# A change to a kernel

A Trainium2 kernel in raw Bass. Each change is traced through the code before it is run; then its result is given, and at the end why.

## The inputs

From the reference program:

~~~python
D_MODEL = 1024
BATCH = 1
SEQ = 512
DEPTH = 2
N_A_LAYERS = DEPTH // 2
N_B_LAYERS = DEPTH - N_A_LAYERS
MLSTM_HEADS = 8
MLSTM_QK_DIM = D_MODEL // 2 // MLSTM_HEADS
MLSTM_V_DIM = D_MODEL // MLSTM_HEADS
MLSTM_CHUNK = 64
MLSTM_SPLITS = [MLSTM_HEADS * MLSTM_QK_DIM, MLSTM_HEADS * MLSTM_QK_DIM, MLSTM_HEADS * MLSTM_V_DIM,
                MLSTM_HEADS * MLSTM_V_DIM, MLSTM_HEADS, MLSTM_HEADS]
MLSTM_IN = sum(MLSTM_SPLITS)
FOX_HEADS = 16
FOX_HEAD_DIM = D_MODEL // FOX_HEADS
FOX_BLOCK = 128
D_FF = 2816
CONV_WIDTH = 3
EPS = 1e-6
GRID_W = 64
CTX_LEN = 256
CHUNK = 128
A_GROUPS = 4
A_W = D_MODEL // 2
A_GROUP_DIM = A_W // A_GROUPS
B_HEAD_DIM = 64
B_W = D_MODEL // 2
B_HEADS = B_W // B_HEAD_DIM
WIN_H = 8
WIN_W = 16
MIX_IN = 2 * A_W + 3 * B_W
MIX_OUT = A_W + B_W
CONV_K = 31
CONV_W = D_MODEL
FFN = 4 * D_MODEL
N_EVEN = (DEPTH + 1) // 2
N_ODD = DEPTH // 2
NEG = -1e30
_drawn_inputs = setup_inputs
def setup_inputs(seed=0):
    out = dict(first_inputs(seed))
    for name, value in second_inputs(seed + 1).items():
        if name != "x":
            out[name + "_2"] = value
    return out
def setup_inputs(seed=0):
    import zlib
    import numpy as np
    out = dict(_drawn_inputs(seed))
    spreads = {}
    factors = {'ctx_2': 7.063,
     'c_ctx_2': 3.069,
     'norm_g_2': 3.366,
     'ln_v_g_2': 8.0,
     'b_sp_2': 7.914,
     'rpb_2': 64.0,
     'b_pw1_2': 35.934,
     'b_dw_2': 26.412,
     'ln_c_g_2': 41.724,
     'ln_c_b_2': 64.0,
     'b_pw2_2': 64.0}
    for name, (base, spread) in spreads.items():
        noise = np.random.default_rng([zlib.crc32(name.encode()), seed]).standard_normal(out[name].shape)
        drawn = base * np.exp(spread * noise) if base else spread * noise
        out[name] = __import__('jax').numpy.asarray(drawn.astype(out[name].dtype))
    for name, factor in factors.items():
        out[name] = (out[name] * factor).astype(out[name].dtype)
    return out
~~~

## The kernel

This version passes the check below. Parts that the changes do not touch are left out, as marked.

~~~python
from contextlib import ExitStack
import concourse.bass as bass
from concourse import mybir
ALU = mybir.AluOpType
ACT = mybir.ActivationFunctionType
AX = mybir.AxisListType
F32 = mybir.dt.float32
F32R = mybir.dt.float32r
P = 128
T = 512
TB = T // P
D = 1024
DT = D // P
CTX = 256
EPS = 1e-6
LN_EXP = "natural_log_exp_and_others"
# ... lines 17 to 21 left out
KC = 4
GC = 256
# ... lines 24 to 26 left out
V_TAPS = CONV_K - PE_TAPS
def ds(a, n):
    return bass.ds(a, n)
# ... lines 30 to 35 left out
ROW = {}
# ... lines 37 to 42 left out
def vector_dmas():
# ... lines 44 to 48 left out
            m = min(count - n, P - r % P)
            found.append((name, n, r, m))
            n += m
# ... lines 52 to 57 stand in the diff
    stages = [(name, 1, 8) for name in MIX_STAGES] + [("m_out", 4, 8)]
    def ffn1(layer):
        for part, n in enumerate((8, 8, 6)):
            stages.append((f"f{layer}_up{part}", n, 8))
            stages.append((f"f{layer}_down{part}", 4, n))
    def ffn2(layer):
        for part in range(4):
# ... lines 65 to 71 stand in the diff
    ffn2(0)
    stages.extend([("p_1", 8, 8), ("p_2", 4, 8)])
    ffn2(1)
    plan, c, g = {}, 0, 0
    for name, n, k in stages:
        plan[name] = dict(name=name, groups=n, ktiles=k, chunk=c, group=g)
# ... lines 78 to 80 left out
FILLS = ["pre0", "mlstm", "ffn0", "kv", "pre1", "fox", "ffn1", "ctx", "even", "mix", "mlp0", "odd", "conf", "mlp1"]
FILL = {name: 8 * i for i, name in enumerate(FILLS)}
# ... lines 83 to 88 left out
def build(nc, a, out, consts):
    plan, chunks = linear_plan()
    with ExitStack() as ctx:
        arena = ctx.enter_context(nc.sbuf_tensor("arena", [P, 212736 // 4], F32))
        origin = 16512
        def at(name, offset, shape, dt=F32):
            return nc.alloc_sbuf_tensor_at(name, shape, dt, offset=origin + offset)
        def sem(name):
            return ctx.enter_context(nc.semaphore(name))
        K = 1024
        X = at("X", 0, [P, DT, T])
        Y = at("Y", 16 * K, [P, DT, T])
        H_hi = at("H_hi", 32 * K, [P, DT, T], F32R)
        H_lo = at("H_lo", 48 * K, [P, DT, T], F32R)
# ... lines 103 to 110 left out
        VT = at("VT", 184 * K + 512, [P, VBLOCKS * P])
        S = at("S", 188 * K, [P, 4, T])
        SQ = at("SQ", 196 * K, [P, 2, T])
        Dg = at("Dg", 200 * K, [P, TB, P])
        root = Dg[:].rearrange("p b n -> p (b n)")
        o = [202 * K]
        def small(name, shape, dt=F32):
            n = 4
            for s in shape[1:]:
                n *= s
            t = at(name, o[0], shape, dt)
            o[0] += -(-n // 32) * 32
            return t
        ident = small("ident", [P, P])
        mask_ts = small("mask_ts", [P, P])
        mask_st = small("mask_st", [P, P])
# ... lines 127 to 133 stand in the diff
        n3 = small("n3", [P, 8, 4])
        mx = small("mx", [P, 4, 4])
        rsum = small("rsum", [P, 4, 4])
        cs = small("cs", [P, 16])
        mods = [small(f"mod{layer}", [P, 48]) for layer in range(2)]
        cmod = small("cmod", [P, 16])
# ... lines 140 to 146 left out
        tok = small("tok", [P, 48])
# ... lines 148 to 157 left out
        o_tm = at("o_tm", 16 * K, [P, TB, D])
        mL = at("mL", 188 * K, [P, 2, 1280])
        mN = at("mN", 198 * K, [P, T])
        xK = at("xK", 112 * K, [P, DT, T])
        xV = at("xV", 128 * K, [P, TB, D])
# ... lines 163 to 171 stand in the diff
        g_tm = at("g_tm", 24 * K, [P, TB, 512])
        nK = at("nK", 112 * K, [P, 4, T])
        nV = at("nV", 120 * K, [P, TB, 512])
# ... lines 175 to 185 left out
        G = ctx.enter_context(nc.psum_tensor("G", [P, 4, 512], F32))
        M = ctx.enter_context(nc.psum_tensor("M", [P, 4, 512], F32))
# ... lines 188 to 190 left out
        chunk_used = sem("chunk_used")
        pair_read = [sem(f"pair_read{p}") for p in range(2)]
        h_ready = sem("h_ready")
        h_hi = sem("h_hi")
        h_lo = sem("h_lo")
# ... lines 196 to 207 left out
        mod_s = sem("mod_s")
# ... lines 209 to 225 left out
        hid_l = sem("hid_l")
        row_a = sem("row_a")
        row_d = sem("row_d")
# ... lines 229 to 235 stand in the diff
            sem(k) for k in ("rp_dma tb_t tb_r tb_b tb_mm tb_e ctx_dma ct_t ct_c wsp_dma sg_t sg_w sg_dg sg_bc sg_b "
# ... lines 237 to 244 stand in the diff
        vt = lambda name, t: VT[:, ROW[name] + t:ROW[name] + t + 1]
        def group_of(name, g):
            return plan[name]["group"] + g
        def wait_read(eng, name, g):
            n = group_of(name, g)
            eng.wait_ge(pair_read[n % 2], n // 2 + 1)
        def wait_all_read(eng, name):
            last = plan[name]["groups"] - 1
            wait_read(eng, name, last - 1)
            wait_read(eng, name, last)
        first_use = lambda name, g: group_of(name, g) // 2
        used_after = lambda name: 4 + 2 * group_of(name, plan[name]["groups"])
        ident4 = ident[:].unsqueeze(1).to_broadcast([P, TB, P])
        def h_ready_wait(eng, name, t):
            eng.wait_ge(h_ready, READY[name] + t + 1)
        def fill_act(act, name, ready, shift, after, n=T, after_upper=None, tiles=range(DT)):
            if after:
                act.wait_ge(chunk_used, after)
            for t in tiles:
                if t == KC and after_upper:
                    act.wait_ge(chunk_used, after_upper)
                h_ready_wait(act, name, t)
# ... lines 267 to 270 left out
                ins.then_inc(h_hi, 1)
        def fill_dve(dve, name, produce, shift, after, n=T, after_upper=None):
            def low(t):
                if t == KC and after_upper:
                    dve.wait_ge(chunk_used, after_upper)
                dve.wait_ge(h_hi, FILL[name] + t + 1)
# ... lines 277 to 291 left out
        def split_act(act, name, ready, src):
            for t in range(DT):
                ready(t)
                act.activation(H_hi[:, t, :], src[:, t, :], ACT.Copy).then_inc(h_hi, 1)
        def split_dve(dve, name, src):
            for t in range(DT):
                dve.wait_ge(h_hi, FILL[name] + t + 1)
                dve.tensor_tensor(H_lo[:, t, :], src[:, t, :], H_hi[:, t, :], ALU.subtract).then_inc(h_lo, 1)
# ... lines 300 to 339 left out
        def pre_dve(dve, name, src, gain, shift, after, blocks=TB):
# ... lines 341 to 368 left out
        def group_steps(eng, name, split, evacuate, spare=None):
# ... lines 370 to 381 left out
        def groups(eng, name, split, evacuate, spare=None):
            finish(group_steps(eng, name, split, evacuate, spare))
        def two(tile, g):
            return tile[:, ds(g * 2, 2), :]
# ... lines 386 to 427 left out
        def ffn1_dve(dve, link, layer, spare=None):
# ... lines 429 to 473 left out
        MOD_UNITS = [(layer, block, quarter) for layer in range(2) for block in range(12) for quarter in range(4)]
# ... lines 475 to 482 left out
        def modulation_steps(dve, link, layer):
            first = 48 * layer
            for n in range(first, first + 48):
                _, block, quarter = MOD_UNITS[n]
                sums = [(0, mod_acc)] + ([(8, ctx_acc)] if layer == 0 and block < 4 else [])
                cols = slice(block * 512, block * 512 + 512)
# ... lines 489 to 491 left out
                for i, (vec, acc) in enumerate(sums):
                    if i:
                        yield
                    for kk in range(2):
# ... lines 496 to 499 left out
                        else:
                            one = dve.scalar_tensor_tensor(acc[:, cols], w, c, acc[:, cols], ALU.mult, ALU.add)
# ... lines 502 to 504 left out
                        one.then_inc(mod_used, 1)
                yield
# ... lines 507 to 513 stand in the diff
            pool.wait_ge(setup_p, 3)
            for c in (0, 32):
                pool.dma_start(rp[:, c:c + 31], a["rpb_2"].rearrange("a h r c -> (a h r) c")).then_inc(rp_dma, 16)
# ... lines 517 to 520 left out
            pool.wait_ge(h_lo, FILL["even"] + 8)
# ... lines 522 to 524 left out
        def mod_columns(pe, layer, first, end):
            if first == 0:
                pe.wait_ge(mod_used, 48 * layer + 48)
            for j in range(first, end):
                src = mod_acc[:, j * P:j * P + P] if j < 48 else ctx_acc[:, (j - 48) * P:(j - 48) * P + P]
                mm = pe.matmul(M[:, 3, j:j + 1], src, ones[:, 0:1], start=(j == 0), stop=(j >= 47),
                               skip_group_check=True)
            if (layer, end) in ((0, 64), (1, 16), (1, 48)):
                mm.then_inc(mod_s, 1)
        def mod_first(dve, link, layer):
            dve.wait_ge(mod_s, layer + 1)
# ... lines 536 to 544 left out
        def mod_rest(dve, link, layer):
            dve.wait_ge(mod_s, 2 * layer + 1)
# ... lines 547 to 555 left out
        HP = 64
# ... lines 557 to 574 left out
            def row(h):
                if h:
                    pe.wait_ge(ml["p"], 4 * h - 1)
                pe.matmul(M[:, 0, :], ident[0:8, h:h + 1].to_broadcast([8, P]), root[0:8, :], start=True,
                          stop=True).then_inc(ml["bc"], 1)
# ... lines 580 to 595 left out
            def turn(t, bank):
                pe.wait_ge(ml["y"], t + 1)
                for b in range(TB):
                    mm = pe.transpose(bank[:, b * P:b * P + P], o_tm[:, b, t * P:t * P + P], ident[:])
                mm.then_inc(ml["t"], 1)
# ... lines 601 to 614 left out
            def woven():
                for name in MIX_WOVEN:
                    yield from linear_units(name, H_hi, H_lo, mode[name[2]], need=h0)
# ... lines 618 to 657 left out
                    def out(i, p, _):
                        act.activation(two(mQ, g), G[:, 2 * p:2 * p + 2, :], ACT.Copy,
                                       scale=0.125).then_inc(pair_read[p], 1)
                elif name[2] == "k":
                    def out(i, p, _):
                        act.activation(two(mK, g), G[:, 2 * p:2 * p + 2, :], ACT.Copy).then_inc(pair_read[p], 1)
                elif name[2] == "v":
                    def out(i, p, _):
                        if g == 0:
                            act.wait_ge(row_t, 1)
                        act.activation(mV[:, :, 2 * g:2 * g + 2, 0:P],
                                       tokens_out(p).rearrange("p b (h n) -> p b h n", h=2),
                                       ACT.Copy).then_inc(pair_read[p], 1)
                else:
                    def out(i, p, _):
                        act.activation(o_tm[:, :, g * GC:g * GC + GC], tokens_out(p),
                                       ACT.Sigmoid).then_inc(pair_read[p], 1)
                        if g:
                            act.preload_act_table_set(LN_EXP)
# ... lines 677 to 717 left out
            def woven():
                for name in MIX_WOVEN:
                    yield from evacuations(name)
# ... lines 721 to 739 left out
        def turned(t):
            return G[:, t % 4, :] if t < 6 else M[:, t - 6, :]
# ... lines 742 to 751 left out
        def mlstm_dve(dve, link, spare):
# ... lines 753 to 775 left out
            def masked(h):
                dve.wait_ge(ml["bc"], h + 1)
                if h:
                    dve.wait_ge(ml["e"], 4 * h)
                dve.tensor_tensor(mN[:].rearrange("p (b n) -> p b n", b=4),
                                  mask_st[:].unsqueeze(1).to_broadcast([P, TB, P]),
                                  M[:, 0, :].rearrange("p (b n) -> p b n", b=4), ALU.subtract).then_inc(ml["n1"], 1)
# ... lines 783 to 789 left out
            def denominators(h):
# ... lines 791 to 799 left out
                dve.scalar_tensor_tensor(n2[:, h, :], n1[:, h, :], EPS * P, stat[:, h, 0:4], ALU.mult,
                                         ALU.add).then_inc(ml["z"], 1)
            def output(h):
                dve.wait_ge(ml["f"], 2 * h + 2)
                wait_read(dve, f"m_o{h // 2}", 0)
                for b in range(TB):
                    y = o_tm[:, b, h * P:h * P + P]
                    one = dve.scalar_tensor_tensor(y, M[:, 2 + b // 2, (b % 2) * (P + 1):(b % 2) * (P + 1) + P],
                                                   n3[:, h, b:b + 1], y, ALU.mult, ALU.mult)
                one.then_inc(ml["y"], 1)
            def woven():
                for name in MIX_WOVEN:
                    yield from lows(name)
            work = woven()
            for h in range(8):
# ... lines 815 to 825 left out
                if h < 7:
                    next(work)
                output(h)
                if h < 4:
# ... lines 830 to 839 stand in the diff
        def skewed(pairs, body, tail):
            for i in range(pairs):
                body(i, i == 0, i == pairs - 1)
            tail()
        def soft_pe(pe, c):
            d, ctx_keys = c["d"], c is near
            def scores(h, e, b):
                hs = slice(HP * e, HP * e + HP)
# ... lines 848 to 858 left out
            def turn(h, b):
                pe.wait_ge(d["pt"], h * 4 + (b + (2 if ctx_keys else 1)))
                pe.wait_ge(d["p"], h * 4 + (b + 1))
                for s in range(6 if ctx_keys else b + 1):
                    bank = 2 + s // 4 if ctx_keys else 2 + b % 2
                    mm = pe.transpose(M[:, bank, (s % 4) * P:(s % 4) * P + P], c["Lg"][:, b, s * P:s * P + P],
                                      ident[:])
                mm.then_inc(d["t"], 1)
            def values(h, e):
                pe.wait_ge(d["pt"], h * 4 + 6)
# ... lines 869 to 875 left out
                mm.then_inc(d["o"], 1)
            def row(h):
                pe.wait_ge(d["n0"], h + 1)
                pe.wait_ge(d["dg"], h + 1)
                pe.matmul(M[:, 1, :], ones[:], Dg[:].rearrange("p b n -> p (b n)"), start=True,
                          stop=True).then_inc(d["bc"], 1)
# ... lines 882 to 935 left out
            def row(h, e):
                act.wait_ge(d["bc"], h + 2)
                act.activation(c["N0"][:, e, :], M[:, 1, :], ACT.Copy).then_inc(d["n0"], 1)
# ... lines 939 to 955 left out
        def soft_dve(dve, link, c, keys_queries, values_in, out_tile, first_tile):
# ... lines 957 to 972 left out
                        link(dve.tensor_tensor_reduce(lg[:, b, 0:n], G[:, b, 0:n], c["N0"][:, e, 0:n], -1.0, least,
                                                      ALU.add, ALU.min, mx[:, b, 0:1]))
                        dve.memset(tok[:, 36 + b:37 + b], 0.0)
                        least = mx[:, b, 0:1]
                    one = dve.tensor_tensor_reduce(lg[:, b, n:n + P], G[:, b, n:n + P], c["N1"][:, e, n:n + P], -1.0,
                                                   least, ALU.add, ALU.min, mx[:, b, 1:2])
                one.then_inc(d["m"], 1)
            def scaled(h, b):
                dve.wait_ge(d["e"], h * 4 + (b + 3))
                n = T + CTX if ctx_keys else (b + 1) * P
                if ctx_keys:
                    link(dve.tensor_scalar(rsum[:, b, 0:1], rsum[:, b, 0:1], rsum[:, b, 1:2], None, ALU.add))
                link(dve.reciprocal(rsum[:, b, 2:3], rsum[:, b, 0:1]))
                dve.tensor_scalar(lg[:, b, 0:n], lg[:, b, 0:n], rsum[:, b, 2:3], None, ALU.mult).then_inc(d["p"], 1)
# ... lines 987 to 990 left out
            def masked(h, e):
                dve.wait_ge(d["n0"], h + 2)
                link(dve.tensor_tensor(c["N1"][:, e, :].rearrange("p (b n) -> p b n", b=4),
                                       c["N0"][:, e, :].rearrange("p (b n) -> p b n", b=4),
                                       mask_ts[:].unsqueeze(1).to_broadcast([P, TB, P]), ALU.add))
            def biases(h):
                link(dve.tensor_copy(tb_head[:], tbias[:, ds(h, 1)].rearrange("p a x k -> p (a x k)")))
            def output(h, e, i):
                dve.wait_ge(d["o"], h + 3)
                out_tile(e, i).then_inc(d["y"], 1)
            def body(i, first, last):
                for e in range(2):
                    h = i * 2 + e
                    for b in range(TB):
# ... lines 1005 to 1016 left out
                        if b == 3 and e == 1 and not last:
                            dve.wait_ge(d["s"], i * 8 + 8)
                            keys_queries(i + 1).then_inc(d["stg"], 1)
                        if b == 3 and not (first and e == 0):
                            output(h + (-1), 1 - e, i if e else i + (-1))
                        if b == 3 and e == 0:
                            dve.wait_ge(d["o"], i * 2 + 2)
                            values_in(i).then_inc(d["stv"], 1)
# ... lines 1025 to 1031 left out
            else:
                diagonal(0)
            keys_queries(0).then_inc(d["stg"], 1)
# ... lines 1035 to 1083 stand in the diff
            load_stage("c_v", cols(w_in, 2048))
            load_stage("n_u", cols(w_in, 0))
            load_stage("n_g", cols(w_in, 512))
            load_stage("n_q", cols(w_in, 1024))
            load_stage("n_k", cols(w_in, 1536))
# ... lines 1089 to 1100 left out
            sp.dma_start(out_v, x_tm[:]).then_inc(done, 16)
            sp.wait_ge(done, 16)
        def bias_rows_pe(pe):
            pe.wait_ge(rp_dma, 32)
            pe.transpose(M[0:64, 2, 0:120], rp[:], ident[0:120, 0:120]).then_inc(tb_t, 1)
        def bias_pe(pe):
            pe.wait_ge(tb_r, 2)
            wait_all_read(pe, "c_v")
            for i in range(0, 2):
                for q in range(2):
                    pe.wait_ge(sel_dma[q], i * 16 + 16)
                    for r in range(4):
                        pe.wait_ge(tb_e, i * 8 + (4 * q + r + 1))
                        for k in range(4):
                            mm = pe.matmul(G[:, r, k * 112:k * 112 + 112],
# ... lines 1116 to 1118 left out
                        if r < 3:
                            mm.then_inc(tb_b, 1)
# ... lines 1121 to 1188 left out
            def keys_queries(i):
                for dst, src in ((Kt[:, 0:T], nK), (Kt[:, T:T + CTX], cK), (near["Qp"], nQ)):
                    one = dve.tensor_copy(dst, src[:, ds(i, 1), :].rearrange("p a n -> p (a n)"))
                return one
            def values_in(i):
                dve.tensor_copy(near["Vp"][:, 0:T].rearrange("p (b n) -> p b n", b=4), nV[:, :, ds(i * P, P)])
                return dve.tensor_copy(near["Vp"][:, T:T + CTX].rearrange("p (b n) -> p b n", b=2),
                                       cV[:, :, ds(i * P, P)])
            def out_tile(e, i):
                return dve.tensor_copy(Y[HP * e:HP * e + HP, ds(i + 4, 1), :].rearrange("p a n -> p (a n)"),
                                       M[0:HP, 0, :])
# ... lines 1200 to 1202 left out
        def add_to_x(dve, name, mod, first, behind=None, spare=None):
# ... lines 1204 to 1342 left out
        def plain(act, name, dst, src=None, func=ACT.Copy, scale=1.0, then=None):
            def evacuate(i, p, g):
                s = src(p) if src else G[:, 2 * p:2 * p + 2, :]
                act.activation(dst(g), s, func, scale=scale).then_inc(pair_read[p], 1)
                if then:
                    then(i, p, g)
            groups(act, name, split_hi, evacuate)
# ... lines 1350 to 1399 left out
            def low(t):
                dve.wait_ge(h_hi, FILL["conf"] + t + 1)
                dve.tensor_tensor(H_lo[:, t, :], Y[:, t, :], H_hi[:, t, :], ALU.subtract).then_inc(h_lo, 1)
# ... lines 1403 to 1421 left out
        def _(sp):
# ... lines 1423 to 1430 left out
            def load_chunk(src, j, n=KC):
# ... lines 1432 to 1435 left out
                else:
                    sp.dma_start(dst, src).then_inc(raw_landed[j], 32)
# ... lines 1438 to 1446 left out
            def cols(w, first):
                wv = w.rearrange("(k p) n -> p k n", p=P)
                return lambda g: wv[:, :, ds(g * GC + first, GC)]
            def pairs(w, first, half):
# ... lines 1451 to 1468 left out
            def ffn1(layer):
                for part, n in enumerate((8, 8, 6)):
                    load_stage(f"f{layer}_up{part}", pairs(a["ffn_w_up"][layer], 8 * P * part, FF1))
                    down = a["ffn_w_down"][layer][8 * P * part:8 * P * part + n * P, :]
                    load_stage(f"f{layer}_down{part}", cols(down, 0))
# ... lines 1474 to 1481 stand in the diff
        @block.gpsimd
        def _(pool):
            pool.memset(v_rows[:], 0.0).then_inc(setup_p, 1)
            pool.memset(ones[:], 1.0).then_inc(chunk_used, 4)
# ... lines 1486 to 1488 left out
            pool.wait_ge(chunk_used, used_after("s0_down3"))
# ... lines 1490 to 1497 left out
        def _(pe):
            def linear_units(name, hi, lo, mode="F", need=None, n=T, behind=None):
                st = plan[name]
                for g in range(st["groups"]):
                    gg = group_of(name, g)
                    p = gg % 2
                    if first_use(name, g):
                        pe.wait_ge(pair_read[p], first_use(name, g))
# ... lines 1506 to 1546 left out
            def linear(name, hi, lo, mode="F", need=None, n=T, behind=None):
                finish(linear_units(name, hi, lo, mode, need, n, behind))
            def from_h(fill):
                return lambda t: pe.wait_ge(h_lo, FILL[fill] + t + 1)
# ... lines 1551 to 1592 left out
            for t in range(DT):
# ... lines 1594 to 1597 left out
                mm.then_inc(setup_t, 1)
# ... lines 1599 to 1601 left out
            def ctx_turns(g, p):
                pe.wait_ge(ctx_dma, 16)
                for t in (2 * g, 2 * g + 1):
                    if t >= 2:
                        pe.wait_ge(ct_c, t - 1)
                    for b in range(2):
                        mm = pe.transpose(M[:, 2 + t % 2, b * P:b * P + P], ctx_tm[:, b, t * P:t * P + P], ident[:])
                    mm.then_inc(ct_t, 1)
# ... lines 1610 to 1612 left out
            def ffn1(layer):
                base = HIDDEN[f"f{layer}"]
                for part in range(3):
                    summed = set()
                    def need(t):
# ... lines 1618 to 1620 left out
                        pe.wait_ge(h_lo, FILL[f"ffn{layer}"] + t + 1)
                    linear(f"f{layer}_up{part}", H_hi, H_lo, need=need,
                           behind=ctx_squares if layer == 1 and part == 2 else None)
                    behind = (None, ctx_turns if layer == 1 else None, squares_behind(f"fpost{layer}"))[part]
                    linear(f"f{layer}_down{part}", hid_hi, hid_lo,
                           need=lambda t, part=part: pe.wait_ge(hid_l, base + 8 * part + t + 2), behind=behind)
            ffn1(0)
            mod_columns(pe, 0, 0, 20)
            norm("kv", between=lambda t: mod_columns(pe, 0, 20 + 3 * t, 23 + 3 * t))
            mod_columns(pe, 0, 44, 64)
            linear("kv_v", H_hi, H_lo, "T", need=from_h("kv"))
# ... lines 1632 to 1642 stand in the diff
        def _(act):
            act.wait_ge(c_dma, 80)
            act.wait_ge(lo_done, 4)
            act.wait_ge(setup_t, 1)
            act.activation(VT[:], G[:, 0:2, :].rearrange("p a n -> p (a n)")[:, 0:VBLOCKS * P],
                           ACT.Copy).then_inc(setup_c, 1)
            act.wait_ge(setup_c, 1)
            act.activation(cs[:], VT[:, ROW["c_2"]:ROW["c_2"] + 16], ACT.Sigmoid).then_inc(cs_ready, 1)
# ... lines 1651 to 1654 left out
            norm_act(act, "pre0", X, lambda t: act.wait_ge(x_ready, t + 1))
# ... lines 1656 to 1665 left out
            norm_act(act, "kv", X, x_from("fpost0"))
            act.wait_ge(g_zero, 1)
            act.dma_start(gate_w[1][0][:], a["kv_w"].rearrange("(k p) n -> p k n", p=P)[:, :, 2048:2064],
                          allow_slow_non_contiguous=True).then_inc(g_dma, 16)
# ... lines 1670 to 1681 stand in the diff
            unscaled_act(act, "ffn1", "post1", 1, used_after("x_out"))
            ffn1_act(act, 1)
            norm_act(act, "fpost1", None, None)
            second_act(act)
        @block.vector
        def _(dve):
            link = Chain(dve, chain_d)
            for n, (s, v) in enumerate(TOKENS):
                dve.memset(tok[:, 8 + n:9 + n], 0.0).then_inc(s, v)
            dve.wait_ge(c_dma, 80)
            for t in range(DT):
                dve.wait_ge(setup_t, t + 2)
                dve.tensor_copy(X[:, t, :], M[:, 2 + t % 2, :]).then_inc(x_ready, 1)
# ... lines 1695 to 1712 left out
            residual_dve(dve, "fpost0", lambda t: vt("norm_ffn_post", t))
            dve.wait_ge(x_ready, RESIDS["fpost0"] + 8)
            dve.memset(tok[:, 6:7], 0.0).then_inc(g_zero, 1)
            pre_dve(dve, "kv", X, lambda t: vt("kv_norm", t), None, used_after("f0_up2"))
            gate_weights_dve(dve, 1)
# ... lines 1718 to 1729 stand in the diff
                         lambda t: unscaled_dve(dve, "ffn1", 1, t - 2) if t >= 2 else None)
            unscaled_dve(dve, "ffn1", 1, 6)
            unscaled_dve(dve, "ffn1", 1, 7)
            ffn1_dve(dve, link, 1)
            lows = group_steps(dve, "c_k", split_lo, None)
# ... lines 1735 to 1738 left out
def finish(steps):
    for _ in steps:
        pass
class Chain:
# ... lines 1743 to 1751 left out
    def wait(self, behind):
        self.engine.wait_ge(self.semaphore, self.n - behind)
# ... lines 1754 to 1787 left out
~~~

## The check

Each version is built for the chip and then run in the instruction-level simulator with its race detector on. The run must end, and the outputs must be finite and agree with the reference within bounds. A version can fail by a data race, a semaphore race, a deadlock, NaN or inf, wrong values, a read of memory that it has not written, or a refusal by the build. The simulator fills memory that was never written with NaN and refuses most reads of bytes that still belong to an earlier tile.

## Change 1, to the kernel above

~~~diff
--- before.py
+++ after.py
@@ -52,6 +52,8 @@
     return found
 VECTOR_DMAS = len(vector_dmas())
 MIX_STAGES = ["m_q0", "m_k0", "m_v0", "m_o0", "m_v1", "m_o1", "m_q1", "m_k1", "m_v2", "m_o2", "m_v3", "m_o3"]
+FOX_STAGES = ["x_q0", "x_g0", "x_q1", "x_g1", "x_q2", "x_g2", "x_q3", "x_g3"]
+FOX_HEADS = 16
 MIX_FIRST, MIX_WOVEN = MIX_STAGES[:6], MIX_STAGES[6:]
 WOVEN_UNITS = [4, 4, 4, 4, 3, 3, 2, 0]
 def linear_plan():
@@ -65,7 +67,7 @@
             stages.append((f"s{layer}_up{part}", 4, 8))
             stages.append((f"s{layer}_down{part}", 4, 8))
     ffn1(0)
-    stages.extend([("kv_v", 4, 8), ("kv_k", 4, 8), ("x_q", 4, 8), ("x_g", 4, 8), ("x_out", 4, 8)])
+    stages.extend([("kv_v", 4, 8), ("kv_k", 4, 8)] + [(name, 1, 8) for name in FOX_STAGES] + [("x_out", 4, 8)])
     ffn1(1)
     stages.extend([("c_k", 2, 8), ("c_v", 2, 8), ("n_u", 2, 8), ("n_g", 2, 8), ("n_q", 2, 8), ("n_k", 2, 8),
                    ("n_v", 2, 8), ("n_out", 4, 8)])
@@ -127,7 +129,7 @@
         ones = small("ones", [P, P])
         eps = small("eps", [P, 1])
         gates_T = small("gates_T", [P, 3, TB, 8])
-        c_T = small("c_T", [P, TB, 16])
+        sel_x = small("sel_x", [16, 16], F32R)
         stat = small("stat", [P, 8, 8])
         n1 = small("n1", [P, 8, 4])
         n2 = small("n2", [P, 8, 4])
@@ -163,9 +165,12 @@
         xQ = at("xQ", 144 * K, [P, DT, T])
         att = at("att", 32 * K, [P, 8192])
         N0 = att[:, 2304:2816]
-        rows = att[:, 0:8192].rearrange("p (j n) -> p j n", n=T)
-        xPT0 = at("xPT0", 160 * K, [P, TB, T])
-        xPT1 = at("xPT1", 168 * K, [P, TB, T])
+        rows = at("rows", 144 * K, [P, 8, T])
+        xPT = [at(f"xPT{e}", (160 + 8 * e) * K, [P, TB, T]) for e in range(2)]
+        xN0 = at("xN0", 176 * K + 128, [P, 2, T])
+        xN1 = at("xN1", 180 * K + 128, [P, 2, T])
+        xL = at("xL", 188 * K, [P, TB, T])
+        x_row = at("x_row", 196 * K, [16, 2, T], F32R)
         ctx_tm = at("ctx_tm", 144 * K, [P, 2, D])
         ct = at("ct", 152 * K, [P, DT, CTX])
         ct_sq = at("ct_sq", 160 * K, [P, 2, CTX])
@@ -229,7 +234,7 @@
         row_t = sem("row_t")
         row_c = sem("row_c")
         ml = {k: sem(f"ml_{k}") for k in ("bc", "n1", "e", "s", "p", "num", "den", "ss", "z", "f", "y", "t")}
-        fx = {k: sem(f"fx_{k}") for k in ("stg", "dg", "bc", "n0", "s", "m", "e", "p", "t", "pt", "o", "y", "stv")}
+        fx = {k: sem(f"fx_{k}") for k in ("bc", "n0", "s", "m", "e", "p", "t", "pt", "o", "y")}
         na = {k: sem(f"na_{k}") for k in ("stg", "stv", "s", "m", "e", "p", "t", "pt", "o", "y")}
         (rp_dma, tb_t, tb_r, tb_b, tb_mm, tb_e, ctx_dma, ct_t, ct_c, wsp_dma, sg_t, sg_w, sg_dg, sg_bc, sg_b, sg_v,
          sg_r, sg_n, sg_m, glu_a, cv_d, cv_s, cv_m, cv_t, cv_y, cv_w, cv_pe, cv_v, fin_t, fin_m, fin_c) = [
@@ -237,8 +242,7 @@
                              "sg_v sg_r sg_n sg_m glu_a cv_d cv_s cv_m cv_t cv_y cv_w cv_pe cv_v fin_t fin_m "
                              "fin_c").split()]
         TOKENS = [(hid_l, 1), (tb_mm, 2), (tb_e, 4), (cv_pe, 2), (cv_d, 2)]
-        TOKENS += [(fx[k], 1) for k in ("n0", "bc")]
-        for d in (fx, na):
+        for d in (na,):
             TOKENS += [(d["t"], 4), (d["m"], 4), (d["pt"], 2), (d["e"], 2), (d["o"], 2), (d["y"], 1)]
         done = sem("done")
         block = ctx.enter_context(nc.Block())
@@ -507,7 +511,7 @@
         def pool_mod(pool):
             pool.wait_ge(h_lo, FILL["pre0"] + 8)
             mod_loads(pool, 0, 48)
-            pool.wait_ge(fx["y"], 17)
+            pool.wait_ge(fx["y"], FOX_HEADS)
             pool.dma_start(ctx_tm[:], a["ctx_2"].rearrange("a (b p) d -> p (a b) d", p=P)).then_inc(ctx_dma, 16)
             pool.wait_ge(chunk_used, used_after("f1_down2"))
             pool.memset(rp[:], NEG).then_inc(setup_p, 1)
@@ -830,10 +834,6 @@
                     next(work)
             finish(work)
             low_turned(dve, range(6, 8))
-        fox = dict(d=fx, pairs=8, Kp=att[:, 0:512], Qp=att[:, 512:1024],
-                   Vp=att[:, 1024:1536], N0=att[:, 1536:2560].rearrange("p (e n) -> p e n", e=2),
-                   N1=att[:, 2560:3584].rearrange("p (e n) -> p e n", e=2),
-                   Lg=att[:, 3584:5632].rearrange("p (q n) -> p q n", q=4), PT=(xPT0, xPT1))
         near = dict(d=na, pairs=4, Kp=att[:, 0:768], Qp=att[:, 768:1280], Vp=att[:, 1280:2048],
                     Lg=att[:, 2048:5120].rearrange("p (q n) -> p q n", q=4),
                     PT=(att[:, 5120:8192].rearrange("p (s n) -> p s n", s=6), nPT1))
@@ -1035,49 +1035,275 @@
             if not ctx_keys:
                 masked(0, 0)
             skewed(c["pairs"], body, tail)
-        def fox_pe(pe):
-            pe.wait_ge(row_c, 4)
-            for b in range(TB):
-                mm = pe.transpose(M[:, 3, b * 16:b * 16 + 16], rows[0:16, 4, b * P:b * P + P], ident[0:16, 0:16])
-            mm.then_inc(row_t, 1)
-            wait_all_read(pe, "x_g")
-            soft_pe(pe, fox)
+        def units_by(h, b):
+            return 2 + sum(1 for k in range(26) if (k // 2, 2 * (k % 2)) <= (h, b)) if (h, b) >= (0, 0) else 2
+        def evacuated_by(h, b, each):
+            done = units_by(*divmod(4 * h + b, 4))
+            return sum((done >= 4 * m + 2) + (each - 1) * (done >= 4 * m + 4) for m in range(7))
+        def fox_pe(pe, linear, linear_units, from_h, squares_behind):
+            def scores(h, b):
+                n, hs = 4 * h + b, slice(HP * (h % 2), HP * (h % 2) + HP)
+                if b == 0 and h % 4 == 0:
+                    wait_read(pe, f"x_q{h // 4}", 0)
+                if n >= 2:
+                    pe.wait_ge(fx["m"], n - 1)
+                pe.matmul(M[:, b % 2, 0:(b + 1) * P], xQ[hs, h // 2, b * P:b * P + P], xK[hs, h // 2, 0:(b + 1) * P],
+                          start=True, stop=True).then_inc(fx["s"], 1)
+            def turn(h, b):
+                n = 4 * h + b
+                if n:
+                    pe.wait_ge(fx["pt"], n)
+                pe.wait_ge(fx["p"], n + 1)
+                for s in range(b + 1):
+                    mm = pe.transpose(M[:, 2, s * P:s * P + P], xL[:, b, s * P:s * P + P], ident[:])
+                mm.then_inc(fx["t"], 1)
+            def values(h):
+                pe.wait_ge(fx["pt"], 4 * h + 4)
+                pe.wait_ge(fx["n0"], min(h + 3, FOX_HEADS))
+                if h:
+                    pe.wait_ge(fx["y"], h)
+                for s in range(TB):
+                    mm = pe.matmul(M[0:HP, 3, s * P:T], xV[:, s, HP * h:HP * h + HP], xPT[h % 2][:, s, s * P:T],
+                                   start=(s == 0), stop=(s == TB - 1), skip_group_check=True)
+                mm.then_inc(fx["o"], 1)
+            def row(h):
+                if h == 0:
+                    pe.wait_ge(row_c, 5)
+                elif h >= 3:
+                    pe.wait_ge(fx["y"], h - 2)
+                if h:
+                    pe.wait_ge(fx["n0"], h)
+                chosen = sel_x[:, h:h + 1].to_broadcast([16, P])
+                for part in range(2):
+                    mm = pe.matmul(M[:, 3, :], chosen, x_row[:, part, :], start=(part == 0), stop=(part == 1))
+                mm.then_inc(fx["bc"], 1)
+            linear("kv_k", H_hi, H_lo, need=from_h("kv"))
+            row(0)
+            linear("x_q0", H_hi, H_lo, need=from_h("pre1"))
+            def woven():
+                for name in FOX_STAGES[1:]:
+                    yield from linear_units(name, H_hi, H_lo, need=from_h("pre1"))
+            work = woven()
+            next(work)
+            wait_all_read(pe, "kv_k")
+            scores(0, 0)
+            next(work)
+            outs = linear_units("x_out", H_hi, H_lo, need=from_h("fox"), behind=squares_behind("post1"))
+            for h in range(FOX_HEADS):
+                for b in range(TB):
+                    if b < 3:
+                        scores(h, b + 1)
+                    elif h < FOX_HEADS - 1:
+                        scores(h + 1, 0)
+                    if b % 2 == 0 and h < 13:
+                        next(work)
+                    if (h, b) in ((14, 2), (15, 0), (15, 2)):
+                        next(outs)
+                    if b == 1 and h < FOX_HEADS - 1:
+                        row(h + 1)
+                    if b == 3:
+                        turn(h, 0)
+                        if h:
+                            values(h - 1)
+                    elif h:
+                        turn(h - 1, b + 1)
+                if h == 12:
+                    finish(work)
+            for b in range(1, TB):
+                turn(FOX_HEADS - 1, b)
+            values(FOX_HEADS - 1)
+            finish(outs)
         def fox_act(act):
+            def keys_out(i, p, g):
+                act.activation(two(xK, g), G[:, 2 * p:2 * p + 2, :], ACT.Copy).then_inc(pair_read[p], 1)
+            def high(t):
+                h_ready_wait(act, "pre1", t)
+                act.activation(H_hi[:, t, :], S[:, t % 4, :], ACT.Copy).then_inc(h_hi, 1)
+            def evacuations(name):
+                g = int(name[3])
+                if name[2] == "q":
+                    def out(i, p, _):
+                        if g == 0:
+                            act.wait_ge(row_c, 5)
+                        act.activation(two(xQ, g), G[:, 2 * p:2 * p + 2, :], ACT.Copy,
+                                       scale=0.125).then_inc(pair_read[p], 1)
+                else:
+                    def out(i, p, _):
+                        act.activation(two(Y, g), G[:, 2 * p:2 * p + 2, :], ACT.Sigmoid).then_inc(pair_read[p], 1)
+                        act.preload_act_table_set(LN_EXP)
+                return group_steps(act, name, split_hi, out)
+            act.wait_ge(mod_s, 1)
+            keys = group_steps(act, "kv_k", split_hi, keys_out)
+            next(keys)
             act.wait_ge(g_mm, 2)
-            act.wait_ge(chunk_used, used_after("x_g"))
-            act.wait_ge(h_lo, FILL["pre1"] + 8)
             act.activation(rows[0:16, 1, :], M[0:16, 2, :], ACT.Identity, bias=b_x[:, 0:1]).then_inc(row_a, 1)
+            next(keys)
+            next(keys)
             act.wait_ge(row_d, 2)
             act.activation(rows[0:16, 2, :], rows[0:16, 2, :], ACT.Exp).then_inc(row_a, 1)
             act.wait_ge(row_a, 6)
-            act.activation(rows[0:16, 9, :], rows[0:16, 2, :], ACT.Ln, bias=1.0).then_inc(row_a, 1)
-            act.wait_ge(row_t, 2)
-            soft_act(act, fox)
-            split_act(act, "fox", lambda t: act.wait_ge(fx["y"], 17), Y)
+            act.activation(rows[0:16, 6, :], rows[0:16, 2, :], ACT.Ln, bias=1.0).then_inc(row_a, 1)
+            for _ in range(3):
+                next(keys)
+            act.wait_ge(row_c, 3)
+            act.activation(x_row[:, 0, :], rows[0:16, 4, :], ACT.Copy, scale=-1.0).then_inc(row_c, 1)
+            for _ in range(3):
+                next(keys)
+            act.wait_ge(chunk_used, used_after("kv_k") - 1)
+            for t in range(KC):
+                high(t)
+            next(keys)
+            act.wait_ge(chunk_used, used_after("kv_k"))
+            for t in range(KC, DT):
+                high(t)
+            finish(keys)
+            def exps(h, b):
+                act.wait_ge(fx["m"], 4 * h + b + 1)
+                act.activation(xL[:, b, 0:(b + 1) * P], xL[:, b, 0:(b + 1) * P], ACT.Exp, bias=mx[:, b, 1:2],
+                               scale=-1.0, accum_out=rsum[:, b, 0:1]).then_inc(fx["e"], 1)
+            def turned(h, b):
+                if b == 0 and h >= 2:
+                    act.wait_ge(fx["o"], h - 1)
+                act.wait_ge(fx["t"], 4 * h + b + 1)
+                act.activation(xPT[h % 2][:, 0:b + 1, b * P:b * P + P],
+                               M[:, 2, 0:(b + 1) * P].rearrange("p (s n) -> p s n", n=P),
+                               ACT.Copy).then_inc(fx["pt"], 1)
+            def row(h):
+                act.wait_ge(fx["bc"], h + 1)
+                act.activation(xN0[:, h % 2, :], M[:, 3, :], ACT.Copy).then_inc(fx["n0"], 1)
+            def mixed(t):
+                act.wait_ge(fx["y"], 2 * t + 2)
+                act.activation(H_hi[:, t, :], Y[:, t, :], ACT.Copy).then_inc(h_hi, 1)
+            row(0)
+            finish(evacuations("x_q0"))
+            def woven():
+                for name in FOX_STAGES[1:]:
+                    yield from evacuations(name)
+            work, taken = woven(), 0
+            for h in range(FOX_HEADS):
+                for b in range(TB):
+                    exps(h, b)
+                    if b == 3:
+                        turned(h, 0)
+                    elif h:
+                        turned(h - 1, b + 1)
+                    if b == 2 and h < FOX_HEADS - 1:
+                        row(h + 1)
+                    for _ in range(evacuated_by(h, b - 2, 3) - taken):
+                        next(work)
+                        taken += 1
+                    n = 4 * h + b - 4 * 13 - 2
+                    if 0 <= n < 6:
+                        if n == 0:
+                            act.wait_ge(chunk_used, used_after("x_g3"))
+                        mixed(n)
+            finish(work)
+            mixed(6)
+            for b in range(1, TB):
+                turned(FOX_HEADS - 1, b)
+            mixed(7)
         def fox_dve(dve, link):
-            dve.wait_ge(chunk_used, used_after("x_g"))
-            link(dve.memset(rows[0:16, 8, :], 1.0))
+            def produce(t):
+                if t >= KC:
+                    dve.wait_ge(h_lo, FILL["pre1"] + t - 3)
+                dve.scalar_tensor_tensor(S[:, t % 4, :], X[:, t, :], vt("norm_mix_pre", 8 + t), root, ALU.mult,
+                                         ALU.mult).then_inc(h_ready, 1)
+            def low(t):
+                dve.wait_ge(h_hi, FILL["pre1"] + t + 1)
+                dve.tensor_tensor(H_lo[:, t, :], S[:, t % 4, :], H_hi[:, t, :], ALU.subtract).then_inc(h_lo, 1)
+            lows = group_steps(dve, "kv_k", split_lo, None)
+            next(lows)
+            link(dve.memset(rows[0:16, 5, :], 1.0))
+            dve.tensor_copy(sel_x[:], ident[0:16, 0:16])
             dve.wait_ge(row_a, 5)
             dve.scalar_tensor_tensor(rows[0:16, 2, :], rows[0:16, 1, :], -1.0, rows[0:16, 1, :], ALU.mult,
                                      ALU.min).then_inc(row_d, 1)
+            next(lows)
             dve.wait_ge(row_a, 7)
-            link(dve.scalar_tensor_tensor(rows[0:16, 3, :], rows[0:16, 1, :], 0.0, rows[0:16, 9, :], ALU.min,
+            link(dve.scalar_tensor_tensor(rows[0:16, 3, :], rows[0:16, 1, :], 0.0, rows[0:16, 6, :], ALU.min,
                                           ALU.subtract))
-            dve.tensor_tensor_scan(rows[0:16, 4, :], rows[0:16, 8, :], rows[0:16, 3, :], 0.0, ALU.mult,
-                                   ALU.add).then_inc(row_c, 2)
-            dve.wait_ge(row_t, 2)
-            link(dve.tensor_copy(c_T[:].rearrange("p b h -> p (b h)"), M[:, 3, 0:64]))
-            wait_all_read(dve, "x_g")
-            def keys_queries(i):
-                dve.tensor_copy(fox["Kp"], xK[:, ds(i, 1), :].rearrange("p a n -> p (a n)"))
-                return dve.tensor_copy(fox["Qp"], xQ[:, ds(i, 1), :].rearrange("p a n -> p (a n)"))
-            def values_in(i):
-                return dve.tensor_copy(fox["Vp"].rearrange("p (b n) -> p b n", b=4), xV[:, :, ds(i * P, P)])
-            def out_tile(e, i):
-                yv = Y[HP * e:HP * e + HP, ds(i, 1), :].rearrange("p a n -> p (a n)")
-                return dve.tensor_tensor(yv, M[0:HP, 0, :], yv, ALU.mult)
-            soft_dve(dve, link, fox, keys_queries, values_in, out_tile, 0)
-            split_dve(dve, "fox", Y)
+            dve.tensor_tensor_scan(rows[0:16, 4, :], rows[0:16, 5, :], rows[0:16, 3, :], 0.0, ALU.mult,
+                                   ALU.add).then_inc(row_c, 1)
+            next(lows)
+            next(lows)
+            dve.wait_ge(row_c, 4)
+            dve.scalar_tensor_tensor(x_row[:, 1, :], rows[0:16, 4, :], -1.0, x_row[:, 0, :], ALU.mult,
+                                     ALU.subtract).then_inc(row_c, 1)
+            next(lows)
+            next(lows)
+            for t in range(KC):
+                produce(t)
+            for t in range(KC):
+                low(t)
+                produce(t + KC)
+            next(lows)
+            for t in range(KC, DT):
+                low(t)
+            finish(lows)
+            def logits(h, b):
+                n, e = b * P, h % 2
+                dve.wait_ge(fx["s"], 4 * h + b + 1)
+                if h:
+                    dve.wait_ge(fx["t"], 4 * (h - 1) + b + 1)
+                dve.memset(tok[:, 32 + b:33 + b], 0.0)
+                least = 3.0e38
+                if b:
+                    link(dve.tensor_tensor_reduce(xL[:, b, 0:n], M[:, b % 2, 0:n], xN0[:, e, 0:n], -1.0, least, ALU.add,
+                                                  ALU.min, mx[:, b, 0:1]))
+                    dve.memset(tok[:, 36 + b:37 + b], 0.0)
+                    least = mx[:, b, 0:1]
+                dve.tensor_tensor_reduce(xL[:, b, n:n + P], M[:, b % 2, n:n + P], xN1[:, e, n:n + P], -1.0, least,
+                                         ALU.add, ALU.min, mx[:, b, 1:2]).then_inc(fx["m"], 1)
+            def scaled(h, b):
+                dve.wait_ge(fx["e"], 4 * h + b + 1)
+                link(dve.reciprocal(rsum[:, b, 2:3], rsum[:, b, 0:1]))
+                part = xL[:, b, 0:(b + 1) * P]
+                dve.tensor_scalar(part, part, rsum[:, b, 2:3], None, ALU.mult).then_inc(fx["p"], 1)
+            def masked(h):
+                dve.wait_ge(fx["n0"], h + 1)
+                link(dve.tensor_tensor(xN1[:, h % 2, :].rearrange("p (b n) -> p b n", b=4),
+                                       xN0[:, h % 2, :].rearrange("p (b n) -> p b n", b=4),
+                                       mask_ts[:].unsqueeze(1).to_broadcast([P, TB, P]), ALU.add))
+            def output(h):
+                dve.wait_ge(fx["o"], h + 1)
+                if h % 4 == 0:
+                    wait_read(dve, f"x_g{h // 4}", 0)
+                y = Y[HP * (h % 2):HP * (h % 2) + HP, h // 2, :]
+                dve.tensor_tensor(y, M[0:HP, 3, :], y, ALU.mult).then_inc(fx["y"], 1)
+            def mixed(t):
+                dve.wait_ge(h_hi, FILL["fox"] + t + 1)
+                dve.tensor_tensor(H_lo[:, t, :], Y[:, t, :], H_hi[:, t, :], ALU.subtract).then_inc(h_lo, 1)
+            masked(0)
+            finish(group_steps(dve, "x_q0", split_lo, None))
+            def woven():
+                for name in FOX_STAGES[1:]:
+                    yield from group_steps(dve, name, split_lo, None)
+            work, taken = woven(), 0
+            for h in range(FOX_HEADS):
+                for b in range(TB):
+                    logits(h, b)
+                    if b >= 2:
+                        scaled(h, b - 2)
+                    elif h:
+                        scaled(h - 1, b + 2)
+                    if b == 0 and h >= 2:
+                        output(h - 2)
+                    if b == 3 and h < FOX_HEADS - 1:
+                        masked(h + 1)
+                    for _ in range(evacuated_by(h, b - 2, 2) - taken):
+                        next(work)
+                        taken += 1
+                    n = 4 * h + b - 4 * 13 - 3
+                    if 0 <= n < 6:
+                        mixed(n)
+            finish(work)
+            last = FOX_HEADS - 1
+            output(last - 1)
+            scaled(last, 2)
+            scaled(last, 3)
+            mixed(6)
+            output(last)
+            mixed(7)
         def second_loads(sp, load_stage, cols, pairs):
             w_in = a["w_in_2"][0]
             load_stage("c_k", cols(w_in, 1536))
@@ -1474,8 +1700,8 @@
             ffn1(0)
             load_stage("kv_v", cols(a["kv_w"], 1024))
             load_stage("kv_k", cols(a["kv_w"], 0))
-            load_stage("x_q", cols(a["fox_w_qg"][0], 0))
-            load_stage("x_g", cols(a["fox_w_qg"][0], 1024))
+            for name in FOX_STAGES:
+                load_stage(name, cols(a["fox_w_qg"][0], {"q": 0, "g": 1024}[name[2]] + GC * int(name[3])))
             load_stage("x_out", cols(a["fox_w_out"][0], 0))
             ffn1(1)
             second_loads(sp, load_stage, cols, pairs)
@@ -1632,11 +1858,7 @@
             pe.wait_ge(g_lo, 2)
             for t in range(DT):
                 gate_rows(1, 16, t)
-            linear("kv_k", H_hi, H_lo, need=from_h("kv"))
-            linear("x_q", H_hi, H_lo, need=from_h("pre1"))
-            linear("x_g", H_hi, H_lo, need=from_h("pre1"))
-            fox_pe(pe)
-            linear("x_out", H_hi, H_lo, need=from_h("fox"), behind=squares_behind("post1"))
+            fox_pe(pe, linear, linear_units, from_h, squares_behind)
             ffn1(1)
             second_pe(pe, linear, norm, from_h, spread, squares_behind)
         @block.scalar
@@ -1670,12 +1892,6 @@
             fill_act(act, "kv", None, None, used_after("f0_up2"))
             gate_weights_act(act, 1)
             plain(act, "kv_v", lambda g: xV[:, :, ds(g * GC, GC)], tokens_out)
-            plain(act, "kv_k", lambda g: two(xK, g))
-            fill_act(act, "pre1", None, None, used_after("kv_k") - 1, T, used_after("kv_k"))
-            act.wait_ge(mod_s, 1)
-            plain(act, "x_q", lambda g: two(xQ, g), None, ACT.Copy, 0.125)
-            plain(act, "x_g", lambda g: two(Y, g), None, ACT.Sigmoid)
-            act.preload_act_table_set(LN_EXP)
             fox_act(act)
             plain(act, "x_out", lambda g: two(Y, g), then=squares_act(act, "post1", Y, "x_out"))
             norm_act(act, "post1", None, None)
@@ -1718,12 +1934,6 @@
             mod_first(dve, link, 0)
             mod_rest(dve, link, 0)
             groups(dve, "kv_v", split_lo, None)
-            groups(dve, "kv_k", split_lo, None)
-            fill_dve(dve, "pre1", lambda t, dst: dve.scalar_tensor_tensor(dst, X[:, t, :], vt("norm_mix_pre", 8 + t),
-                                                                          root, ALU.mult, ALU.mult),
-                     None, used_after("kv_k") - 1, T, used_after("kv_k"))
-            groups(dve, "x_q", split_lo, None)
-            groups(dve, "x_g", split_lo, None)
             fox_dve(dve, link)
             groups(dve, "x_out", split_lo, None)
             residual_dve(dve, "post1", lambda t: vt("norm_mix_post", 8 + t),
~~~

### Trace

1. Hunks in order.
- FOX_STAGES: eight one-group stages replace x_q and x_g (4 groups each). FOX_HEADS = 16.
- c_T [P,TB,16] F32 (256 B) gives way to sel_x [16,16] F32R (64 B).
- rows moves to 144K, 8 slots of 2 KiB (144K..160K). xPT0/1 at 160K and 168K, xN0 at 176K+128, xN1 at 180K+128, xL at 188K (8 KiB), x_row at 196K (4 KiB).
- fx loses stg, dg, stv, p stays; the fx tokens go. pool_mod waits fx["y"] >= 16.
- The fox dict goes; fox_pe, fox_act and fox_dve are rewritten; loads and callers follow.

2. Stage numbering. Groups: kv_v 4, kv_k 4, then q0,g0,q1,g1,... one each, total 8, as before. Group parity is unchanged downstream. Is wait_all_read or wait_read on a one-group stage safe? `wait_read(pe, f"x_q{h // 4}", 0)` uses group 0 only. `wait_all_read(pe, "kv_k")` has four groups. No remaining "x_g" or "x_q" name is printed; unseen lines cannot be judged. The load for x_g takes `1024 + GC*g`, matching `cols(...,1024)` with g; with one group, `cols(w, first)(0)` gives the same columns.

3. rows at 144K. xQ is at 144K, [P,8,512] F32 = 16 KiB, the same bytes. Rows slots 0..7: 1 at 146K, 2 at 148K, 3, 4, 5, 6. The scan result in slot 4 is read by ACT (x_row part 0) and DVE (part 1), both before row_c 5. xQ's first write: `if g == 0: act.wait_ge(row_c, 5)`. ACT's increment makes 4, DVE's 5. Slots 1, 2, 3, 6 are read by DVE before the scan, chained by link or queue plus the semaphore; the wait on 5 covers them. Did the mLSTM use slot 0 and 3 of the former rows? That code is not printed apart from `root[0:8,:]`; row_a starts at 4 and row_d at 1 by then, consistent with `row_a >= 5`, `row_d >= 2` in the old text. If the hidden mLSTM code uses `rows[0:8, j]` with j up to 9, slot 8 and 9 would be out of bounds. Its `root[0:8, :]` shows rows elsewhere; the hidden lines decide this, so it is not guessed at.

4. row_c count. Old: fox waited row_c 4 after `then_inc(row_c, 2)`, so the prior value is 2. New: scan +1 makes 3, ACT waits 3 and adds 1 (4), DVE waits 4 and adds 1 (5). Each wait is met by a single order. row_t is no longer incremented in fox; the old waits `row_t, 2` were removed with it. Later row_t users: none printed.

5. x_row part 0 = Copy(-c) rounded to F32R; part 1 = (c * -1) - part0, the residual. The row matmul sums both: -c_k broadcast, via sel column h broadcast to [16,128]. Then logits: `tensor_tensor_reduce(out, M, xN0, -1.0, least, ALU.add, ALU.min)`: (M + xN0) * -1, min. No term for the query's c is added; softmax is shift invariant along keys, and even the old reduce used only N0 and N1, so no change in value. exp(scale -1 * x + bias min) = exp(logit - max). mx[:,b,1:2] holds the min of -logit = -max. Good. Was N0 in the old code of the same sign? c is a cumulative log f; the logit is c_q - c_k, so -c_k is right.

6. Legality of the row matmul: sel_x [16,128] F32R broadcast with step 0 stationary, moving [16,512] F32R, output bank 3, 512 columns. Partition 0..15 for both. The passing code does ident broadcast `ident[0:8, h:h+1].to_broadcast([8,P])`, an accepted form. sel_x is written as F32R by tensor_copy on DVE from ident; x_row by ACT and DVE as F32R. Exact 0/1 in sel_x. Does anything order sel_x's write before PE? DVE's later increment making row_c 5 is behind it in DVE's queue; `pe.wait_ge(row_c, 5)`. An in-order engine's later completion implies the earlier one, by the strict FIFO statement with the pipeline flush. Between the two DVE instructions several chained waits (row_a 7) sit as well.

7. S and xL overlap. S at 188K is [P,4,T] = 8 KiB, 188K..196K; xL is the same bytes. SQ 196K..200K = x_row. Is SQ in use by the "kv" norm when x_row is written? SQ is squares read by PE; the kv norm finished before H_lo of kv, and root came from it. ACT's x_row write follows row_c 3, which follows g_mm 2 (gate matmuls issued after all kv norm). Closed. Are gate weights at S or SQ? gate_w's address is not printed. S written by produce: t in 0..3 before; last readers of S are fill "kv". High kv reads S by ACT and DVE low; produce follows them behind DVE's own chained wait (the link on the rows memset), and the ACT read of kv was awaited by low's h_hi wait. Then xL's first write in logits follows DVE's own lows of pre1; ACT's high(t) precedes via h_hi. Closed.

8. The pre1 fill. produce(0..3) writes S 0..3, then low(t) waits h_hi and produce(t+4) waits `h_lo >= FILL+t-3`; for t=4, FILL+1, satisfied by low(0). H_hi[0..3] overwriting: ACT waits `chunk_used, used_after("kv_k") - 1`, the lower chunk of the last kv_k group consumed, then `used_after("kv_k")` for the upper. H_lo writes by DVE have no chunk_used wait in low(t), where fill_dve had one; but low waits h_hi, and ACT incremented that after its own chunk_used wait. Are PE's lo-matmuls covered by the same chunk increment? The old pair used the same thresholds for both, so yes.

9. kv_k deadlock check, PE waiting on raw split. ACT: keys generator with four groups; steps per group are hidden, but group_steps seems to yield per half split and evacuation. ACT does 1, then 2, 3, 3, 1 = 10 nexts, then finish. DVE: 1, 1, 2, 2, 1 = 7, then finish. evacuated_by uses each=3 for ACT and 2 for DVE, plus `units_by`. Hence three ACT yields per group (two splits, one evacuation), 12 ACT, 8 DVE. ACT's order over time: next, wait g_mm 2, ... The wait `chunk_used >= used_after("kv_k") - 1` comes after 9 nexts, that is three groups evacuated; yet the last group's first half must already be split for PE to use it. In a one-ahead generator such a split could be placed before the evacuation of the earlier group; the body is lines 370 to 381, left out. The old plain ran groups fully, with fill after. Here PE needs the lower half of group 3 split before `used - 1`, by ACT's split_hi.

10. With the tenth next issued only after high(0..3), the yield layout decides. If yields fall after (split half 0), (split half 1), (evacuate), group 3's half 0 would be the tenth next, after the wait, a cycle. If splits run ahead by one pair, as the opening in the weave suggests, it is fine. Test against evacuated_by: `done >= 4m+2` and `(each-1)*(done >= 4m+4)`, m from 0 to 6; each 4m+4 gate adds 2 for ACT and 1 for DVE. So for seven stages ACT takes 3 each, released 1 after two units and 2 after four. The PE unit is four per stage (26 + 2 = 28 = 7*4). At done = 4m+2, the lower half of stage m is consumed; one ACT next then follows. At 4m+4 two follow: one for the upper half and an evacuation.

11. Stage m's splits must exist before its units run. If the first next at done=4m+2 were stage m's own first split, units 1 and 2 would wait on it: n=0 needs two units, which PE issues before scores(0,1). ACT: exps(0,0) needs fx m 1 from logits(0,0), which needs scores(0,0), which PE issues after the first `next(work)`. So if the first split came by next(work), PE would already block, ACT having done none. A design with splits running ahead (the split of the later chunk is done once the earlier chunk's slot is free) matches: next after lower half consumed does the split of the chunk that reuses it, next after four does the other split, then the evacuation. Likewise kv_k: after nine nexts three groups are evacuated and group 3's splits are done; the tenth next after lower-half use then splits for a later stage's chunk, matching "used - 1". The layout is consistent across both places.

12. Weave of psum G: pair p 0/1 from groups; PE waits pair_read before a pair's reuse. Stage m+2 needs pair_read of stage m, evacuated when done ≥ 4m+4 with a lag of two blocks (`b - 2`). PE's next stage m+2 starts four units later, two blocks per unit, so ACT's evacuation comes in time. x_out's `next(outs)` at (14,2), (15,0), (15,2): units need H_hi/H_lo of "fox" t in 0..3 first. mixed(n) on ACT at n=0 is h=13,b=2: waits y >= 2, long met, and H_hi free: `used_after("x_g3")`. units_by final: k to 25, (12,2), so work ends at h=12; ACT waits met after PE's finish. DVE mixed one block later waits h_hi. mixed(5), n=5, is h=14,b=3, wants y >= 12, which is output(11) at h=13. Good. mixed(6) needs y 14; output(13) was issued at (15,0). mixed(7) needs y 16. PE: the third next(outs) at (15,2) needs at most tiles through a half-chunk; if a unit covers kc 0..3 and 4..7 (units of four per stage), two halves per group times two tiles of hi: a unit may need tiles 4..7. Unit order is "4 units per stage": likely k halves by column halves. Stages consume chunk halves after units 2 and 4, so units 1 and 2 use the lower half, units 3 and 4 the upper. Third unit needs tiles from 4 to 7, with need(7) waiting h_lo of mixed(7), which needs y 16, which needs values(15), issued by PE after.

13. Does that third next reach need(7)? `next` runs until the next yield. Three nexts yield after units 1, 2, 3 if the yield follows a unit. In fox `next(work)` first is unit 1, second unit 2, and units_by starts at 2, so each next issues a unit. Completed at 2 → lower chunk half consumed; chunks hold KC = 4 ktiles. GC=256 columns are two 128-column blocks, so per half there are two units by column block or two units of two k-tiles. Under two k-tiles per unit, unit 3 needs tiles 4,5 (mixed(5) done by h=14,b=3 on DVE at (15,0)), and three nexts cover tiles 0..5: exactly the six mixed tiles placed inside the loop (n < 6). This matches, unit 1 at (14,2) needing tiles 0,1, unit 2 tiles 2,3, unit 3 tiles 4,5, before the loop ends. Under column blocks unit 3 would deadlock; the six in-loop tiles indicate the k-pair layout. Closed as far as printed.

14. PSUM banks. scores in M 0/1, wait m >= n-1: score n reuses the bank of n-2, whose logits count n-1. Good. M2 turn: waits pt >= n. M3: row(h+1) at (h,1), values(h-1) at (h,3). row(h+1) writes bank 3 after `y >= h-1` (output(h-2) done, values(h-2) issued at (h-1,3)) and n0 >= h+1. values(h-1) waits `n0 >= min(h+2,16)`: row(h+1) is index h+1, copied makes n0 h+2. Good. Then `y >= h-1`, met. row(1): n0>=1. row(2): h=2, no y needed: values(0) is issued at (1,3), after row(2) at (1,1). Good; row(3) waits y 1. Before row(0), bank 3 was mod_columns, read by mod_rest on DVE: `mod_s` waits sit on DVE before fox; row(0) waits row_c 5 from later DVE. Closed. ACT reads M2 gate rows with PE scores later; turn(0) far later.

15. Timing among engines at h=0. PE: (0,3) turn(0,0) waits p 1; DVE scaled(0,0) after logits(0,2), which needs scores(0,2) issued at (0,1). Row(1) at (0,1) waits n0>=1. ACT row(1) at (0,2). DVE masked(1) at (0,3). logits(1,0) waits t >= 1 (turn(0,0), issued (0,3)); scores(1,0) issued at (0,3) before. turn(0,3) at PE (1,2); scores(1,3) before it at (1,2). logits(1,3) waits t 4. scaled(0,3) at DVE (1,1). ACT exps(1,2) then turned(0,3). Fine. output(0) at DVE (2,0), values(0) at PE (1,3) waits pt 4 and n0 3 (row(2) by ACT at (1,2)). Row(3) at PE (2,1) waits y 1. Good.

16. rsum/mx hazards. logits(h,b) writes mx[b,1] over exps(h-1,b)'s bias: t-wait implies p implies e. rsum[b,0] by ACT exps(h,b), and scaled(h-1,b) read it: exps(h,b) follows logits(h,b) after scaled(h-1,b), for b=2: scaled(h-1,2) at (h,0). Good. xN0[(h+1)%2] rewritten by ACT row(h+1) while logits(h-1) read it: ACT at (h,2) waits bc h+2, PE's row(h+1) waits y>=h-1; ACT has done exps(h,2) which waited m from logits(h,2), after all logits(h-1). masked(h-1) earlier too. For xPT[h%2] rewrite: `o >= h-1` covers values(h-2). Causal zeros: values uses columns s*P:T with s-row blocks, filled from blocks b>=s only. Good. start clears the bank bits for quadrants 0-1; s=1.. accumulate on set bits.

17. Race detector on same-engine order: mixed on DVE reads Y written by output on DVE; mixed waits h_hi after ACT waited y. output's y: gate Y written by ACT sigmoid, `wait_read(x_g{h//4})` at h%4==0. Y columns `two(Y,g)` are heads 4g..4g+3. Good. scaled's dve write then PE turn waits p. masked: xN1 linked. `dve.memset(tok...)` neighbours serve as spacers between linked ops as in the old code. The Chain link waits? The tensor_tensor_reduce reading xN1 follows the link. reciprocal linked to tensor_scalar. Second reduce reads mx[b,0] after link and memset. sel_x link trailing fine; x_row part 1 reads slot 4 behind row_c 4.

18. Y before fox: Y at 16K; o_tm is at 16K as well, mLSTM, long over. Y had post-norm data of ffn0 (fpost0), and residual read it on DVE before kv; ACT's sigmoid of g0 follows. PE reads xQ/xK: values waits on xV via kv_v: pair reads are chained, `wait_all_read kv_k` implies earlier ACT writes. scores(0) needs xK: yes. Space: xN1 ends 184K+128, under VT at 184K+512. xN0 176K+128 ends 180K+128. What lies at 176K..176K+128 and below is hidden; hid and mod accumulators may live there. mod_acc is still being summed for layer 1 on DVE? modulation steps for layer 1 run as spare in later parts; before its wait on fx["y"] pool loads 0..48 only. mod_acc layer 0 was consumed by mod_columns before kv. The addresses are left out; the +128 offset suggests deliberate placement.

19. wait values: `pool.wait_ge(fx["y"], 16)` — tokens removed, so y reaches exactly 16. ctx_tm 144K..152K overwrites xQ after y 16: all scores done. mod in x_out "behind" unaffected. n0, bc counts 16 each. fx m: one per block. chunk_used unchanged total 64 per stage order.

20. Weighing. Riskiest: unit layout with x_out's third next and the kv_k tenth next, on hidden lines, which the six in-loop tiles and the `used - 1` wait fit; and the row reuse of M bank 3, closed by `pe.wait_ge(fx["n0"], min(h + 3, FOX_HEADS))`. No printed fault stands. Residual risk is deadlock or a race in the weave. Forecast: it passes.

Verdict before the run: it passes the check (chance of passing: 70 in 100).

### Result

The version passed the check. It also gave the right result on a Trainium2 chip.

## Why change 1 passed

A near version failed with a data race:

~~~text
RaceCondition: Single-core race (core 0)
READ(H_hi_51) without proper synchronization with prior op WRITE(H_hi_51) which is Activation instruction #450, but this READ is only synchronized with Activation instructions through #445.
Prior Instruction I-15847 : ACT Activation wait:S[h_ready]>=17 out=[dt.float32r@H_hi_51_set:[[4096, 128], [1, 512]]] in=[dt.float32@S_62_set:[[2048, 128], [1, 512]], 0, 1, 0] func=ActivationFunctionType.Copy  update:S[h_hi]++1
[cut]
~~~

From that version to this one:

~~~diff
--- before.py
+++ after.py
@@ -1859,5 +1859,4 @@
             for t in range(DT):
                 gate_rows(1, 16, t)
-            linear("kv_k", H_hi, H_lo, need=from_h("kv"))
             fox_pe(pe, linear, linear_units, from_h, squares_behind)
             ffn1(1)
~~~

The tight place is H_hi, one buffer that kv_k reads and pre1 overwrites. ACT's `high(t)` is held by `act.wait_ge(chunk_used, used_after("kv_k") - 1)` for the lower tiles and `used_after("kv_k")` for the upper. Those thresholds mean "kv_k has finished with these tiles" only if kv_k's matmuls run once. Here `linear("kv_k", H_hi, H_lo, need=from_h("kv"))` stands only in `fox_pe`, so the count is honest, and DVE's `low(t)` follows through `h_hi`.

The near version kept the call in the caller too. The first pass brings `chunk_used` to the threshold, so ACT starts pre1. The second pass waits on `from_h("kv")`, already met, and reads H_hi while it is being rewritten. The message fits: a READ of H_hi ordered only through Activation #445, against Activation #450, a Copy from S into H_hi waiting `h_ready>=17`. That this is pre1's first `high(t)`, and the read a matmul of the repeated kv_k, is likely; the message names no reader, and `READY` is not printed.

The rule comes from the code's own counting: a cumulative wait protects a buffer only if every reader lies behind the counted increments. The version passed in the simulator and gave the right result on the chip.

The trace in hindsight. Step 8 decided it: the two `chunk_used` waits guard the H_hi overwrite. No step checked that kv_k is issued once.

Step 19, "chunk_used unchanged total 64": the total is unchanged, but the 64 is false; the eight groups add 2 each, 16, as the old x_q and x_g did.

Step 3, "Slots 1, 2, 3, 6 are read by DVE before the scan": false for 2 and 3. Slot 2 is read by ACT (the Exp and the Ln, the latter making `row_a` 7), and slot 3, with slot 5 that the step leaves out, is read by the scan itself; the wait on `row_c` 5 covers them all.

Step 18, "consumed by mod_columns before kv": true of the kv matmuls, since `mod_columns(pe, 0, 44, 64)` stands before `linear("kv_v", ...)`, but not of the kv norm, since that call stands after `norm("kv", ...)`.

Steps 9 to 13 rested on the left-out bodies of `group_steps` and `linear_units`, step 3 on hidden mLSTM rows, step 18 on hidden addresses. The pass settles the deadlock doubts about the tenth kv_k `next` and the third `next(outs)`, and shows no harm from the other two.

To carry over. When a call that feeds a cumulative semaphore moves into a helper, check that the old call is gone: a second run reads its operands after the counted waits have already released the buffer.
